# A change to a kernel

A Trainium2 kernel in raw Bass for eight cores. Each change is traced through the code before it is run; then its result is given, and at the end why.

## The inputs

From the reference program:

~~~python
D_MODEL = 1024
BATCH = 1
SEQ = 1024
DEPTH = 1
DEC_BATCH = 8
DEC_SEQ = 1
PAST_LEN = 8192
PAGE_SIZE = 128
MIX_WIDTH = D_MODEL
MLSTM_WIDTH = MIX_WIDTH // 2
N_MLSTM_HEADS = 4
MLSTM_HEAD_DIM = MLSTM_WIDTH // N_MLSTM_HEADS
POOL_WIDTH = MIX_WIDTH - MLSTM_WIDTH
POOL_WINDOWS = (2, 4, 8, 16)
N_POOL_GROUPS = len(POOL_WINDOWS)
POOL_GROUP_DIM = POOL_WIDTH // N_POOL_GROUPS
POOL_BUF = max(POOL_WINDOWS) - 1
D_FF = -(-8 * D_MODEL // (3 * 256)) * 256
CHUNK = 128
IN_COLS = 4 * MLSTM_WIDTH + 2 * N_MLSTM_HEADS + POOL_WIDTH
EPS = 1e-6
kernel_name = "hymba_mlstm_multiscale_pool_decoder_step"
_drawn_inputs = setup_inputs
def setup_inputs(seed: int = 0) -> dict:
    key = jax.random.key(seed)
    ks = jax.random.split(key, 20)
    H, dh = N_MLSTM_HEADS, MLSTM_HEAD_DIM
    nrm = jax.random.normal
    f32 = jnp.float32
    b_i = 0.1 * nrm(ks[6], (DEPTH, H), f32)
    b_f = 3.0 + 0.5 * nrm(ks[7], (DEPTH, H), f32)
    return {
        "x_prompt": nrm(ks[0], (BATCH, SEQ, D_MODEL), f32),
        "x_sample": nrm(ks[1], (DEC_BATCH, DEC_SEQ, D_MODEL), f32),
        "state_mlstm_C": 0.05 * nrm(ks[2], (DEPTH, DEC_BATCH, H, dh, dh), f32),
        "state_mlstm_n": 0.5 * nrm(ks[3], (DEPTH, DEC_BATCH, H, dh), f32),
        "state_mlstm_m": nrm(ks[4], (DEPTH, DEC_BATCH, H), f32),
        "state_pool_buf": nrm(ks[5], (DEPTH, DEC_BATCH, POOL_BUF, POOL_WIDTH), f32),
        "g_mix": 1.0 + 0.05 * nrm(ks[8], (DEPTH, D_MODEL), f32),
        "w_in": nrm(ks[9], (DEPTH, D_MODEL, IN_COLS), f32) * D_MODEL ** -0.5,
        "b_gate": jnp.concatenate([b_i, b_f], axis=-1),
        "g_head": 1.0 + 0.05 * nrm(ks[10], (DEPTH, MLSTM_WIDTH), f32),
        "w_pool": nrm(ks[11], (DEPTH, N_POOL_GROUPS, POOL_GROUP_DIM, POOL_GROUP_DIM), f32) * POOL_GROUP_DIM ** -0.5,
        "pool_scale": 1.0 + 0.1 * nrm(ks[12], (DEPTH, POOL_WIDTH), f32),
        "w_out": nrm(ks[13], (DEPTH, MIX_WIDTH, D_MODEL), f32) * MIX_WIDTH ** -0.5,
        "g_ffn": 1.0 + 0.05 * nrm(ks[14], (DEPTH, D_MODEL), f32),
        "w_gate": nrm(ks[15], (DEPTH, D_MODEL, D_FF), f32) * D_MODEL ** -0.5,
        "w_up": nrm(ks[16], (DEPTH, D_MODEL, D_FF), f32) * D_MODEL ** -0.5,
        "w_down": nrm(ks[17], (DEPTH, D_FF, D_MODEL), f32) * D_FF ** -0.5,
        "g_final": 1.0 + 0.05 * nrm(ks[18], (D_MODEL,), f32),
    }
def setup_inputs(seed=0):
    import zlib
    import numpy as np
    out = dict(_drawn_inputs(seed))
    spreads = {}
    factors = {'g_head': 3.222}
    for name, (base, spread) in spreads.items():
        noise = np.random.default_rng([zlib.crc32(name.encode()), seed]).standard_normal(out[name].shape)
        drawn = base * np.exp(spread * noise) if base else spread * noise
        out[name] = __import__('jax').numpy.asarray(drawn.astype(out[name].dtype))
    for name, factor in factors.items():
        out[name] = (out[name] * factor).astype(out[name].dtype)
    return out
~~~

## The kernel

This version passes the check below. Parts that the changes do not touch are left out, as marked.

~~~python
from contextlib import ExitStack
import numpy as np
import concourse.bass as bass
import concourse.mybir as mybir
F32 = mybir.dt.float32
F32R = mybir.dt.float32r
ACT = mybir.ActivationFunctionType
ALU = mybir.AluOpType
AX = mybir.AxisListType
NCORES = 8
P = 128
T, D = 1024, 1024
KT = D // P
H = G = 4
W = H * P
BUF = 15
# ... lines 17 to 22 stand in the diff
SAMPLE = N - 1
CHUNK = slice(0, P)
EPS = 1e-6
NEG = -1e30
KSCALE = float(P) ** -0.5
# ... lines 28 to 31 left out
    out, at = {}, 0
# ... lines 33 to 37 left out
CONST, NCONST = spans(CONST_COLS)
J_KV, J_Q = 0, KT
# ... lines 40 to 44 left out
J_DOWN = J_GU + 2 * FT
DOWN_PARTS = ((0, 8), (8, 16), (16, FT))
NCH = J_DOWN + len(DOWN_PARTS) * KT
K1 = 2
NRING = 8
NMORE = (4, 7, 5)
NSLOT = NRING + sum(NMORE)
J_MORE = J_Q + NRING
# ... lines 53 to 67 stand in the diff
    "dve_pool": "pool_mean*4 s_win*4 s_pool_mean pooled s_kv s_C",
# ... lines 69 to 76 left out
def trunk_program():
    nc = bass.Bass("TRN2", target_bir_lowering=False)
    def inp(name, shape):
        return nc.dram_tensor(name, shape, F32, kind="ExternalInput").ap()
    def outp(name, shape):
        return nc.dram_tensor(name, shape, F32, kind="ExternalOutput").ap()
    x_own_d = inp("x_own", [P, KT, E])
# ... lines 84 to 90 stand in the diff
    w_out_d = inp("w_out", [KT, P, KT, P])
    w_gu_d = inp("w_gu", [2 * FT, P, KT, P])
# ... lines 93 to 103 left out
    at = [base]
    def place(name, shape, dt=F32):
        size = 4
        for n in shape[1:]:
            size *= n
        t = nc.alloc_sbuf_tensor_at(name, shape, dt, offset=at[0])
        at[0] += size + (-size) % 32
        return t
    vecs = place("vecs_sb", [P, NVEC])
    consts = place("consts_sb", [P, NCONST])
    ones = place("ones", [P, P])
    eps = place("eps", [P, 1])
    half = place("half", [P, H])
    x_own = place("x_own_sb", [P, KT, E])
# ... lines 118 to 132 stand in the diff
    lf_total = place("lf_total", [P, H])
    e_hist = place("e_hist", [P, HT, H])
    e_peak = place("e_peak", [P, H])
    w_hist = place("w_hist", [P, HT, H])
    top = place("top", [H, 2])
    m_diag = place("m_diag", [H, H])
    gi = place("gi", [H, 2, N])
    gf = place("gf", [H, 2, N])
    fabs = place("fabs", [H, N])
    b_row = place("b_row_sb", [H, P])
    m_row = place("m_row", [H, P])
    ib_row = place("ib_row", [H, P])
    r_row = place("r_row", [H, P])
    em_row = place("em_row", [H, P])
    g_row = place("g_row", [H, P])
    cols = place("cols", [P, 2, H])
# ... lines 149 to 152 left out
    s_bc = place("s_bc", [P, 3, H])
# ... lines 154 to 161 stand in the diff
    xh_mov = [place(f"xh_mov{i}", [P, 2, KT, P], F32R) for i in range(3)]
    hist_end = at[0]
    k_hist = place("k_hist", [P, HT, W])
    v_hist = place("v_hist", [P, HT, H, P + 1])
    sq = place("sq", [P, KT * E])
    assert at[0] <= nc.sbuf_top, (at[0], nc.sbuf_top)
    at[0] = kv_at
# ... lines 169 to 171 left out
    wt = place("wt", [P, H, P])
    pt = place("pt", [P, H, P])
    qg = place("qg", [P, H, P])
    k_tok = place("k_tok", [P, H, P])
    v_tok = place("v_tok", [P, H, P + 1])
# ... lines 177 to 180 left out
    s_kv = place("s_kv", [P, H, P])
# ... lines 182 to 190 left out
    at[0] = own_at
    hid_f = place("hid_f", [P, 2, N])
    sig = place("sig", [P, 2, N])
    hid = place("hid", [P, FT, N])
# ... lines 195 to 201 stand in the diff
    y_out = place("y_out", [P, KT, N])
    more.append(place("more_2", [P, NMORE[2], KT * P]))
    assert at[0] <= nc.sbuf_top
    slots = [ring[:, i] for i in range(NRING)] + [m[:, i] for m, n in zip(more, NMORE) for i in range(n)]
# ... lines 206 to 208 left out
    def rows(name, first, n):
        return vecs[first:first + n, VEC[name]]
    ident = consts[:, CONST["ident"]]
    before = consts[:, CONST["before"]]
# ... lines 213 to 217 left out
    with ExitStack() as ctx:
        def sem(name):
            return ctx.enter_context(nc.semaphore(name))
        ps = ctx.enter_context(nc.psum_tensor("ps", [P, 8, 512], F32))
        ev, step_value = {}, {}
# ... lines 223 to 229 left out
        def at(name, nth=0):
            return ev[name], step_value[name][nth - 1]
        vecs_in, consts_in, x_own_in, wg_in, C_in = (sem(n) for n in ("vecs_in", "consts_in", "x_own_in", "wg_in", "C_in"))
        xh_in = [sem(f"xh_in{i}") for i in range(3)]
# ... lines 234 to 244 stand in the diff
        gate_done, gu_done, gu_norm, sig_done, gu_prod, hid_done = (sem(n) for n in (
# ... lines 246 to 264 left out
        def chunk_dims(j):
            if j == J_POOL:
                return G
            if j >= J_DOWN:
                a, b = DOWN_PARTS[(j - J_DOWN) % len(DOWN_PARTS)]
                return b - a
            return KT
        def slot(j):
            return j % NRING if j < J_MORE else (NRING + j - J_MORE) % NSLOT
        def fill(j):
            if j < J_MORE:
                return j // NRING + 1
            rounds, i = divmod(NRING + j - J_MORE, NSLOT)
            return rounds + (J_MORE // NRING if i < NRING else 1)
# ... lines 279 to 285 stand in the diff
            return UNIT_BANK[n]
        def unit_cols(n):
# ... lines 288 to 305 stand in the diff
        def _(sp):
# ... lines 307 to 389 left out
        def _(pool):
            pool.memset(eps[:], EPS).then_inc(ev["ones_set"], 1)
# ... lines 392 to 398 stand in the diff
                pool.tensor_tensor(xh_mov[j % 3][:, 1, ks], xh_raw[:, j % 3, ks], xh_mov[j % 3][:, 0, ks].bitcast(F32),
                                   ALU.subtract).then_inc(xh_lo, 1)
# ... lines 401 to 408 left out
            pool.wait_ge(*at("own_xn_hi"))
            pool.tensor_tensor(xn_mov[:, :, 1, :], own_f[:, :, C0:E], xn_mov[:, :, 0, :].bitcast(F32), ALU.subtract)\
# ... lines 411 to 421 stand in the diff
            pool.wait_ge(*at("s_bc"))
# ... lines 423 to 440 left out
            pool.tensor_tensor(s_col[:, 9, :], s_col[:, 8, :], half[:], ALU.pow).then_inc(ev["s_rstd"], 1)
        @block.scalar
# ... lines 443 to 455 stand in the diff
                act.wait_ge(first_in[j], 16)
                act.activation(xh_mov[j][:, 0, 0:K1], xh_raw[:, j, 0:K1], ACT.Copy).then_inc(ev["first_hi"], 1)
            def hist_square(j):
                act.wait_ge(xh_in[j % 3], 16 * (j // 3 + 1))
                if j:
                    act.wait_ge(xh_ssq, j)
# ... lines 462 to 479 stand in the diff
            first_hi(1)
            hi(1)
            hist_hi(0)
# ... lines 483 to 489 stand in the diff
            hi(3)
# ... lines 491 to 498 left out
            act.activation(own_rstd[:], ps[:, 7, 0:E], ACT.Sqrt, bias=eps[:], scale=1.0 / D).then_inc(ev["own_std"], 1)
            hi(7)
# ... lines 501 to 532 stand in the diff
            act.activation(gabs[:], gabs[:], ACT.Exp, scale=-1.0).then_inc(ev["f_exp"], 1)
# ... lines 534 to 537 left out
            act.wait_ge(*at("r_row"))
            act.activation(g_row[:], r_row[:], ACT.Exp, bias=top[:, 1:2]).then_inc(ev["g_row"], 1)
# ... lines 540 to 548 stand in the diff
            act.wait_ge(*at("h_out"))
# ... lines 550 to 575 left out
        def _(dve):
# ... lines 577 to 580 left out
            def along(col, n):
                p, k = col.shape
                return col.rearrange("p (k a) -> p k a", a=1).to_broadcast([p, k, n])
# ... lines 584 to 594 left out
            def hist_sum(j):
                dve.wait_ge(xh_sq, j + 1)
# ... lines 597 to 624 stand in the diff
                    ins = dve.scalar_tensor_tensor(out=s_acc[:], in0=raw_chunk(k), scalar=xs, in1=s_acc[:], op0=ALU.mult,
                                                   op1=ALU.add)
                ins.then_inc(s_added, 1)
# ... lines 628 to 631 left out
            dve.tensor_tensor(wg_f[:], wg_raw[:], along(vec("g_mix"), 2 * H), ALU.mult).then_inc(ev["wg_scaled"], 1)
            lo(2)
# ... lines 634 to 641 stand in the diff
                              ALU.subtract).then_inc(ev["wg_lo"], 1)
            dve.wait_ge(*at("own_sq"))
            dve.tensor_reduce(own_rstd[:], sq_own.rearrange("p k t -> p t k"), AX.X, ALU.add).then_inc(ev["own_ssq"], 1)
# ... lines 645 to 647 left out
            dve.wait_ge(*at("own_std"))
# ... lines 649 to 695 stand in the diff
            dve.tensor_scalar(gf[:, 0, :], gf[:, 0, :], 0.0, None, ALU.min).then_inc(ev["row_min"], 1)
            dve.wait_ge(*at("row_min"))
            dve.wait_ge(*at("row_ln"))
            dve.tensor_tensor(gf[:, 0, :], gf[:, 0, :], fabs[:], ALU.subtract).then_inc(ev["row_lf"], 1)
            dve.wait_ge(*at("f_min"))
            dve.wait_ge(*at("f_ln"))
            dve.tensor_tensor(lf[:], lf[:], gabs[:], ALU.subtract).then_inc(ev["hist_lf"], 1)
            dve.wait_ge(*at("hist_lf"))
            dve.tensor_reduce(lf_total[:], lf[:].rearrange("p j h -> p h j"), AX.X, ALU.add).then_inc(ev["lf_sum"], 1)
            dve.wait_ge(*at("row_lf"))
            dve.tensor_tensor_scan(b_row[:], ones[0:H, :], f_own, 0.0, ALU.mult, ALU.add).then_inc(ev["b_scan"], 1)
            dve.wait_ge(*at("b_scan"))
            dve.tensor_tensor(ib_row[:], i_own, b_row[:], ALU.subtract).then_inc(ev["ib_row"], 1)
# ... lines 709 to 711 left out
            dve.tensor_copy(top[:, 1:2], ps[0:H, 6, TOTAL_COL:TOTAL_COL + 1]).then_inc(ev["hist_total"], 1)
            dve.wait_ge(*at("hist_e"))
            dve.tensor_reduce(e_peak[:], e_hist[:].rearrange("p j h -> p h j"), AX.X, ALU.max).then_inc(ev["e_max"], 1)
            dve.wait_ge(*at("e_turned"))
            dve.tensor_reduce(top[:, 0:1], ps[0:H, 6, 0:P], AX.X, ALU.max).then_inc(ev["e_top"], 1)
            dve.wait_ge(*at("e_top"))
            dve.wait_ge(*at("hist_total"))
            dve.tensor_tensor(top[:, 1:2], top[:, 1:2], top[:, 0:1], ALU.max).then_inc(ev["m_start"], 1)
            dve.wait_ge(*at("m_start"))
            dve.tensor_scalar(m_diag[:], ident[0:H, 0:H], top[:, 1:2], None, ALU.mult).then_inc(ev["m_diag"], 1)
            dve.tensor_tensor_scan(m_row[:], f_own, i_own, top[:, 1:2], ALU.add, ALU.max).then_inc(ev["m_scan"], 1)
            dve.wait_ge(*at("m_spread"))
# ... lines 724 to 729 stand in the diff
            dve.tensor_tensor(s_row[:, 1:2], s_row[:, 0:1], s_i, ALU.max).then_inc(ev["s_m"], 1)
            dve.wait_ge(*at("s_m"))
# ... lines 732 to 756 stand in the diff
# ... lines 757 to 763 left out
# ... lines 764 to 770 stand in the diff
# ... lines 771 to 825 left out
# ... lines 826 to 832 stand in the diff
            dve.tensor_tensor(C_s[:], C_s[:], s_kv[:], ALU.add).then_inc(ev["s_C"], 1)
# ... lines 834 to 890 left out
        def _(pe):
# ... lines 892 to 896 left out
            def own_gates():
                pe.wait_ge(*at("own_xn_lo"))
                pe.wait_ge(*at("wg_lo"))
                out = ps[0:96 + H, 7, 0:2 * N].rearrange("q (a t) -> q a t", a=2)
                for k in range(KT):
                    ins = pe.matmul(out, wg_row[:, k, :], xn_mov[:, k], start=k == 0, stop=k == KT - 1)
                ins.then_inc(ev["gates_done"], 1)
            def unit_begin(n):
# ... lines 905 to 911 stand in the diff
                    pe.wait_ge(*at("k_by_tok"))
            def own_unit(n):
# ... lines 914 to 919 left out
                if n == U_Q:
                    pe.wait_ge(*at("own_hn"))
# ... lines 922 to 927 stand in the diff
                        first, last = begin and i == 0, end and i == len(ks) - 1
                        if j < 2 and k == 0:
                            pe.wait_ge(*at("first_hi", j + 1))
                        elif j == HT:
                            pe.wait_ge(*at("own_xn_lo"))
                        elif j < 2 and k == K1 or j >= 2 and first:
# ... lines 934 to 976 stand in the diff
                    ins = pe.matmul(out[:, h * P:(h + 1) * P], ident[0:n, h:h + 1].to_broadcast([n, P]), rows_,
                                    start=True, stop=True)
                return ins
# ... lines 980 to 982 left out
            kv_tokens((0, 1), range(0, OWN_NORM_AFTER), end=False)
# ... lines 984 to 1022 stand in the diff
            for d in range(1, HT):
                pe.matmul(ps[:, 6, d * H:HT * H], ones[:], lf[:, 0:HT - d, :].rearrange("p j h -> p (j h)"),
# ... lines 1025 to 1038 stand in the diff
                ins = pe.matmul(ps[:, 6, h:h + 1], s_acc[:, h * P:(h + 1) * P], ones[:, 0:1], start=True, stop=True)
# ... lines 1040 to 1048 stand in the diff
            pe.wait_ge(*at("em_row"))
# ... lines 1050 to 1066 left out
                                    start=j == 0, stop=j == HT - 1)
# ... lines 1068 to 1074 stand in the diff
            pe.wait_ge(unit_evac, U_U)
# ... lines 1076 to 1093 left out
            for h in range(H):
# ... lines 1095 to 1101 stand in the diff
            own_unit(U_O + 3)
# ... lines 1103 to 1183 left out
def kernel(x_prompt, x_sample, state_mlstm_C, state_mlstm_n, state_mlstm_m, state_pool_buf, g_mix, w_in, b_gate, g_head,
# ... lines 1185 to 1187 left out
        return np.asarray(a, dtype=np.float32)
# ... lines 1189 to 1193 left out
    w = arr(w_in)[0]
# ... lines 1195 to 1201 stand in the diff
        "w_out": tiles(w_out[0]),
# ... lines 1203 to 1205 left out
    bias = arr(b_gate)[0]
    b_row = np.zeros((P, 1), np.float32)
    b_row[0:H, 0], b_row[32:32 + H, 0] = bias[0:H], bias[H:]
    i = np.arange(P)
    ident = np.eye(P, dtype=np.float32)
    before = (i[:, None] < i[None, :]).astype(np.float32)
# ... lines 1212 to 1248 left out
    def tokens(c):
        return res[c]["y"].transpose(2, 1, 0).reshape(N, D)
# ... lines 1251 to 1262 left out
    return tuple(np.ascontiguousarray(a) for a in (
        y_prompt, y_sample, C_prompt, n_prompt, m_prompt, buf_prompt, C_sample, n_sample, m_sample, buf_sample))
~~~

## The check

Each version is built for the chip and then run in the instruction-level simulator with its race detector on. The run must end, and the outputs must be finite and agree with the reference within bounds. A version can fail by a data race, a semaphore race, a deadlock, NaN or inf, wrong values, a read of memory that it has not written, or a refusal by the build. The simulator fills memory that was never written with NaN and refuses most reads of bytes that still belong to an earlier tile.

## Change 1, to the kernel above

~~~diff
--- before.py
+++ after.py
@@ -17,6 +17,8 @@
 WINDOWS = (2, 4, 8, 16)
 FT = 2816 // P
 HT = T // P - 1
+KV = 2 * W + 2 * H
+VG = W // 2 + H
 E = BUF + P + 1
 N = P + 1
 C0 = E - N
@@ -53,15 +55,15 @@
 U_Q, U_U, U_O, U_POOL = 0, H, 2 * H, 3 * H
 UNITS = 4 * H
 STEPS = {
-    "pool_set": "ones_set*2 half_set rows_zeroed v_ones first_lo*2 ubuf_first own_xn_lo",
+    "pool_set": "ones_set*2 half_set rows_zeroed first_lo*2 ubuf_first own_xn_lo",
     "pool_second": "v_tok_one s_decayed win1 win2 win3 win4 h_rstd s_rstd",
-    "act_norm": "first_hi*2 wg_hi*3 own_sq own_std own_xn_hi",
+    "act_norm": "first_hi*2 wg_hi*2 own_sq own_std own_xn_hi hist_std",
     "act_gates": "gates_rows row_abs row_exp row_ln f_abs f_exp f_ln hist_w g_row em_row s_exp",
     "act_heads": "k_by_tok w_exp h_squared",
     "act_roots": "ffn_std y_std",
-    "dve_norm": "wg_scaled wg_lo*3 own_ssq own_rstd own_xn own_hn",
-    "dve_gates": "rows_out row_sum*2 g_sum*2 g_scaled g_bias g_all f_min row_min row_lf hist_lf lf_sum b_scan ib_row hist_e "
-                 "hist_total e_max e_top m_start m_diag m_scan e_rel r_row",
+    "dve_norm": "wg_scaled wg_lo*2 own_ssq own_rstd own_xn own_hn hist_rstd hist_coef std_out",
+    "dve_gates": "rows_out row_sum*2 g_raw g_scaled g_bias g_all f_min row_min row_lf hist_lf lf_sum b_scan ib_row hist_e "
+                 "hist_total e_max e_top m_start m_diag m_scan e_rel r_row hist_wr",
     "dve_decode_gates": "s_f s_m s_args*3 s_diag",
     "dve_chunk": "v_by_tok s_k_out k_by_channel cols_out s_bc state_before exponent gend_out q_scaled weighed wv_out",
     "dve_heads": "den_neg den_max den_inv h_out ubuf_last s_ki s_nf s_n s_nq h_ssq h_mean",
@@ -84,7 +86,7 @@
     x_hist_d = inp("x_hist", [HT, P, KT, P])
     vecs_d = inp("vecs", [P, NVEC])
     consts_d = inp("consts", [P, NCONST])
-    w_kv_d = inp("w_kv", [KT, P, 2 * W])
+    w_kv_d = inp("w_kv", [KT, P, KV])
     w_g_d = inp("w_g", [P, KT, 2 * H])
     w_quo_d = inp("w_quo", [3 * H, P, KT, P])
     w_pool_d = inp("w_pool", [P, G, P])
@@ -118,15 +120,17 @@
     hn = place("hn", [P, KT, E])
     wg_raw = nc.alloc_sbuf_tensor_at("wg_raw", [P, KT, 2 * H], F32, offset=at[0])
     wg_f = nc.alloc_sbuf_tensor_at("wg_f", [P, KT, 2 * H], F32, offset=at[0] + KT * 2 * H * 4)
+    own_f = nc.alloc_sbuf_tensor_at("own_f", [P, KT, E], F32, offset=at[0] + 2 * KT * 2 * H * 4)
+    own_f_end = at[0] + 2 * KT * 2 * H * 4 + KT * E * 4
     k_fm = place("k_fm", [P, H, N])
-    s_acc = place("s_acc", [P, 2 * W])
-    ring = place("ring", [P, NRING, KT * P])
-    wg = place("wg", [P, KT, 4 * H], F32R)
+    s_acc = place("s_acc", [P, KV])
+    assert own_f_end <= at[0]
+    ring = place("ring", [P, NRING, KV])
     wg_row = place("wg_row", [P, KT, 96 + H], F32R)
-    g_rows = place("g_rows", [4 * H, P])
     own_rows = place("own_rows", [96 + H, N])
     own_rstd = place("own_rstd", [P, E])
     hist_rstd = place("hist_rstd", [P, 3, HT])
+    w_rel = place("w_rel", [P, HT, H])
     ghist = place("ghist", [P, HT, 2 * H])
     gabs = place("gabs", [P, HT, H])
     lf = place("lf", [P, HT, H])
@@ -154,8 +158,8 @@
     s_col = place("s_col", [P, 12, H])
     ubuf = place("ubuf", [P, G, BUF + 1])
     kv_at = at[0]
-    kv_hi = place("kv_hi", [P, KT, 2 * W], F32R)
-    kv_lo = place("kv_lo", [P, KT, 2 * W], F32R)
+    kv_hi = place("kv_hi", [P, KT, KV], F32R)
+    kv_lo = place("kv_lo", [P, KT, KV], F32R)
     own_at = at[0]
     xn_mov = place("xn_mov", [P, KT, 2, N], F32R)
     xh_raw = place("xh_raw", [P, 3, KT, P])
@@ -195,7 +199,6 @@
     more.append(place("more_1", [P, NMORE[1], KT * P]))
     assert at[0] <= hist_end
     at[0] = hist_end
-    own_f = nc.alloc_sbuf_tensor_at("own_f", [P, KT, E], F32, offset=hist_end)
     sq2 = place("sq2", [P, KT, N])
     rstd2 = place("rstd2", [P, N])
     y_g = place("y_g", [P, KT, N])
@@ -234,11 +237,10 @@
         first_in = [sem(f"first_in{i}") for i in range(2)]
         ring_in = [sem(f"ring_in{i}") for i in range(NSLOT)]
         stored = sem("stored")
-        xh_hi, xh_lo, xh_sq, xh_ssq, xh_sum, xh_std, xh_rstd, xh_scale = (sem(n) for n in (
-            "xh_hi", "xh_lo", "xh_sq", "xh_ssq", "xh_sum", "xh_std", "xh_rstd", "xh_scale"))
+        xh_hi, xh_lo, xh_sq, xh_ssq, xh_sum = (sem(n) for n in ("xh_hi", "xh_lo", "xh_sq", "xh_ssq", "xh_sum"))
         w_hi, w_lo = sem("w_hi"), sem("w_lo")
-        kv_done, gates_hist, gates_out, gates_turned, k_evac, v_evac, wv_pool, wv_dve = (sem(n) for n in (
-            "kv_done", "gates_hist", "gates_out", "gates_turned", "k_evac", "v_evac", "wv_pool", "wv_dve"))
+        kv_done, g_evac, k_evac, v_evac, wv_pool, wv_dve = (sem(n) for n in (
+            "kv_done", "g_evac", "k_evac", "v_evac", "wv_pool", "wv_dve"))
         unit_done, s_added, unit_evac, o_evac, pool_evac = (sem(n) for n in (
             "unit_done", "s_added", "unit_evac", "o_evac", "pool_evac"))
         out_done, resid, x_gained, x_sq = (sem(n) for n in ("out_done", "resid", "x_gained", "x_sq"))
@@ -279,7 +281,14 @@
         def chunk_in(j):
             return ring_in[slot(j)], 16 * fill(j)
         def raw_chunk(j):
-            return slots[slot(j)][:, 0:chunk_dims(j) * P]
+            return slots[slot(j)][:, 0:KV if j < J_Q else chunk_dims(j) * P]
+        def own_values(t):
+            return t.rearrange("p (a c) -> p a c", a=2)[:, :, 0:W // 2]
+        def hist_bank(j):
+            return 3 * (j % 2)
+        def hist_vg(j):
+            b = hist_bank(j)
+            return ps[:, b + 1:b + 3, 0:VG]
         def weights(j):
             return raw_chunk(j).rearrange("p (k n) -> p k n", n=P)
         def unit_bank(n):
@@ -288,18 +297,19 @@
             return E if U_U <= n < U_O else N
         def own(n):
             return x_own[:, n, C0:E]
-        UNIT_BANK = (5,) + (3, 2) * (U_POOL // 2 - 1) + (3, 7, 4, 2, 3)
+        K_BANK, V_BANK, WORK_BANK = 3, 4, 2
+        UNIT_BANK = (5,) + (4, 3) * (U_POOL // 2 - 1) + (4, 7, 2, 3, 4)
         GU_BANK = (0, 2, 4)
-        OUT_BANK = (7, 4, 2, 3) * 2
+        OUT_BANK = (7, 2, 3, 4) * 2
         FIRST_MORE = {J_MORE: ((kv_done, HT + 1), (xh_sq, HT)), J_MORE + NMORE[0] + NMORE[1]: (at("outer_done"), (xh_ssq, HT))}
         WARM_UP = 11
         OWN_NORM_AFTER = 5
         GATES_AFTER = 4
-        KV_BREAKS = (5, 7)
+        SUMS_AFTER = 4
+        OWN_BREAKS = (3, 5, 6)
         WV_POOL = (0, 1, 2)
         TOTAL_COL = 64
         SSQ_COL = 2 * N
-        GTOK_COL = 2 * P
         DOWN_BANK = (7, 0, 2, 3, 4, 5, 1, 7)
         block = ctx.enter_context(nc.Block())
         @block.sync
@@ -392,7 +402,6 @@
             pool.memset(ones[:], 1.0).then_inc(ev["ones_set"], 1)
             pool.memset(half[:], -0.5).then_inc(ev["half_set"], 1)
             pool.memset(wg_row[:].bitcast(F32), 0.0).then_inc(ev["rows_zeroed"], 1)
-            pool.memset(v_hist[:, :, :, P:P + 1], 1.0).then_inc(ev["v_ones"], 1)
             def hist_lo(j):
                 pool.wait_ge(xh_hi, j + 1)
                 ks = slice(K1 if j < 2 else 0, KT)
@@ -411,11 +420,12 @@
                 .then_inc(ev["own_xn_lo"], 1)
             for j in range(3, HT):
                 hist_lo(j)
-            pool.wait_ge(*at("hist_w"))
+            pool.wait_ge(*at("hist_wr"))
+            pool.wait_ge(*at("std_out"))
             for j in WV_POOL:
                 pool.wait_ge(v_evac, j + 1)
                 pool.tensor_tensor(v_hist[:, j], v_hist[:, j],
-                                   w_hist[:, j, :].rearrange("p (h a) -> p h a", a=1).to_broadcast([P, H, P + 1]),
+                                   w_rel[:, j, :].rearrange("p (h a) -> p h a", a=1).to_broadcast([P, H, P + 1]),
                                    ALU.mult).then_inc(wv_pool, 1)
             pool.wait_ge(kv_done, HT + 1)
             pool.memset(v_tok[:, :, P:P + 1], 1.0).then_inc(ev["v_tok_one"], 1)
@@ -443,13 +453,12 @@
         def _(act):
             def hi(j):
                 act.wait_ge(*chunk_in(j))
-                for cols_ in (slice(0, W), slice(W, 2 * W)) if j == 0 else (slice(0, 2 * W),):
+                for cols_ in (slice(0, W), slice(W, KV)) if j == 0 else (slice(0, KV),):
                     act.activation(kv_hi[:, j, cols_], raw_chunk(j)[:, cols_], ACT.Copy, scale=vec("g_mix", j)).then_inc(w_hi, 1)
             def hist_hi(j):
                 act.wait_ge(xh_in[j % 3], 16 * (j // 3 + 1))
                 if j >= 3:
                     act.wait_ge(kv_done, j - 2)
-                    act.wait_ge(gates_hist, j - 2)
                 ks = slice(K1 if j < 2 else 0, KT)
                 act.activation(xh_mov[j % 3][:, 0, ks], xh_raw[:, j % 3, ks], ACT.Copy).then_inc(xh_hi, 1)
             def first_hi(j):
@@ -462,18 +471,9 @@
                 else:
                     act.wait_ge(*at("own_ssq"))
                 act.activation(sq_h, xh_raw[:, j % 3], ACT.Square).then_inc(xh_sq, 1)
-            def hist_root(j):
-                act.wait_ge(xh_sum, j + 1)
-                act.activation(hist_rstd[:, 0, j:j + 1], ps[:, 7, SSQ_COL + j:SSQ_COL + j + 1], ACT.Sqrt, bias=eps[:], scale=1.0 / D)\
-                   .then_inc(xh_std, 1)
             def hist_keys(j):
                 act.wait_ge(kv_done, j + 1)
-                act.wait_ge(xh_scale, j + 1)
-                if j == 0:
-                    act.wait_ge(*at("own_hn"))
-                    act.wait_ge(*at("own_xn_lo"))
-                act.activation(k_hist[:, j], ps[:, 2 * (j % 3), :], ACT.Copy, scale=hist_rstd[:, 2, j:j + 1])\
-                   .then_inc(k_evac, 1)
+                act.activation(k_hist[:, j], ps[:, hist_bank(j), :], ACT.Copy).then_inc(k_evac, 1)
             first_hi(0)
             act.wait_ge(vecs_in, 16)
             hi(0)
@@ -483,7 +483,6 @@
             hist_hi(1)
             hi(2)
             act.wait_ge(*at("wg_scaled"))
-            act.activation(wg[:, :, 0:2 * H], wg_f[:], ACT.Copy).then_inc(ev["wg_hi"], 1)
             act.wait_ge(*at("rows_zeroed"))
             act.activation(wg_row[:, :, 0:H], wg_f[:, :, 0:H], ACT.Copy).then_inc(ev["wg_hi"], 1)
             act.activation(wg_row[:, :, 32:32 + H], wg_f[:, :, H:2 * H], ACT.Copy).then_inc(ev["wg_hi"], 1)
@@ -501,32 +500,37 @@
             hist_square(0)
             act.wait_ge(*at("own_xn"))
             act.activation(xn_mov[:, :, 0, :], own_f[:, :, C0:E], ACT.Copy).then_inc(ev["own_xn_hi"], 1)
-            for j in range(1, 3):
-                hist_square(j)
-            hist_root(0)
+            hist_keys(0)
+            hist_keys(1)
             hist_hi(3)
-            hist_keys(0)
-            hist_root(1)
-            hist_keys(1)
-            for j in range(3, HT):
-                hist_square(j)
-                hist_root(j - 1)
-                if j + 1 < HT:
-                    hist_hi(j + 1)
-                hist_keys(j - 1)
-                if j == GATES_AFTER + 1:
-                    act.wait_ge(*at("rows_out"))
-                    act.activation(gi[:, 0, :], own_rows[0:H], ACT.Identity, bias=rows("b_row", 0, H))
-                    act.activation(gf[:, 0, :], own_rows[32:32 + H], ACT.Identity, bias=rows("b_row", 32, H))
-                    act.activation(gi[:, 1, :], own_rows[64:64 + H], ACT.Copy)
-                    act.activation(gf[:, 1, :], own_rows[96:96 + H], ACT.Copy).then_inc(ev["gates_rows"], 1)
-            hist_root(HT - 1)
+            hist_square(1)
+            hist_square(2)
+            hist_hi(4)
+            hist_square(3)
+            hist_keys(2)
+            hist_hi(5)
+            hist_square(4)
+            hist_keys(3)
+            hist_hi(6)
+            hist_square(5)
+            hist_square(6)
+            hist_keys(4)
+            act.wait_ge(*at("rows_out"))
+            act.activation(gi[:, 0, :], own_rows[0:H], ACT.Identity, bias=rows("b_row", 0, H))
+            act.activation(gf[:, 0, :], own_rows[32:32 + H], ACT.Identity, bias=rows("b_row", 32, H))
+            act.activation(gi[:, 1, :], own_rows[64:64 + H], ACT.Copy)
+            act.activation(gf[:, 1, :], own_rows[96:96 + H], ACT.Copy).then_inc(ev["gates_rows"], 1)
+            hist_keys(5)
+            act.wait_ge(xh_sum, HT)
+            act.activation(hist_rstd[:, 0, :], ps[:, 7, SSQ_COL:SSQ_COL + HT], ACT.Sqrt, bias=eps[:], scale=1.0 / D)\
+               .then_inc(ev["hist_std"], 1)
             act.wait_ge(*at("row_sum"))
             act.activation(fabs[:], gf[:, 0, :], ACT.Abs).then_inc(ev["row_abs"], 1)
             act.wait_ge(*at("row_abs"))
             act.activation(fabs[:], fabs[:], ACT.Exp, scale=-1.0).then_inc(ev["row_exp"], 1)
             act.wait_ge(*at("row_exp"))
             act.activation(fabs[:], fabs[:], ACT.Ln, bias=ones[0:H, 0:1]).then_inc(ev["row_ln"], 1)
+            hist_keys(HT - 1)
             act.wait_ge(*at("g_all"))
             act.activation(gabs[:], ghist[:, :, H:2 * H], ACT.Abs).then_inc(ev["f_abs"], 1)
             act.wait_ge(*at("f_abs"))
@@ -540,9 +544,8 @@
             act.activation(em_row[:], m_row[:], ACT.Exp, scale=-1.0).then_inc(ev["em_row"], 1)
             act.wait_ge(*at("s_args"))
             act.activation(s_row[:, 2:5], s_row[:, 2:5], ACT.Exp).then_inc(ev["s_exp"], 1)
-            hist_keys(HT - 1)
             act.wait_ge(kv_done, HT + 1)
-            act.activation(k_tok[:], ps[:, 2 * (HT % 3), :].rearrange("p (h t) -> p h t", h=H), ACT.Copy, scale=KSCALE)\
+            act.activation(k_tok[:], ps[:, K_BANK, :].rearrange("p (h t) -> p h t", h=H), ACT.Copy, scale=KSCALE)\
                .then_inc(ev["k_by_tok"], 1)
             act.wait_ge(*at("exponent"))
             act.activation(wt[:], wt[:], ACT.Exp).then_inc(ev["w_exp"], 1)
@@ -597,28 +600,18 @@
                 if j >= 2:
                     dve.wait_ge(xh_sum, j - 1)
                 dve.tensor_reduce(hist_ssq[:, j % 2, :], sq_h.rearrange("p k t -> p t k"), AX.X, ALU.add).then_inc(xh_ssq, 1)
-            def gates_evac(j):
-                dve.wait_ge(gates_hist, j + 1)
-                if j:
-                    dve.wait_ge(gates_turned, j)
-                dve.tensor_reduce(g_rows[:], ps[0:4 * H, 6, 0:2 * P].rearrange("q (a t) -> q t a", a=2), AX.X, ALU.add)\
-                   .then_inc(gates_out, 1)
-            def hist_scale(j):
-                dve.wait_ge(xh_std, j + 1)
-                dve.reciprocal(hist_rstd[:, 1, j:j + 1], hist_rstd[:, 0, j:j + 1]).then_inc(xh_rstd, 1)
-                dve.wait_ge(xh_rstd, j + 1)
-                dve.tensor_scalar(hist_rstd[:, 2, j:j + 1], hist_rstd[:, 1, j:j + 1], KSCALE, None, ALU.mult)\
-                   .then_inc(xh_scale, 1)
+            def hist_gates(j):
+                dve.wait_ge(kv_done, j + 1)
+                dve.tensor_copy(ghist[:, j, :].rearrange("p (a h) -> p a h", a=2), hist_vg(j)[:, :, W // 2:VG]).then_inc(g_evac, 1)
             def hist_values(j):
                 dve.wait_ge(kv_done, j + 1)
-                if j == 0:
-                    dve.wait_ge(*at("own_xn_lo"))
-                dve.tensor_scalar(v_hist[:, j, :, 0:P], ps[:, 2 * (j % 3) + 1, :].rearrange("p (h t) -> p h t", h=H),
-                                  hist_rstd[:, 1, j:j + 1], None, ALU.mult).then_inc(v_evac, 1)
+                dve.tensor_copy(v_hist[:, j, :, 0:P].rearrange("p (a h) t -> p a h t", a=2),
+                                hist_vg(j)[:, :, 0:W // 2].rearrange("p a (h t) -> p a h t", t=P)).then_inc(v_evac, 1)
             def sample_product(k):
                 xs = hn[:, k, E - 1:E]
                 if k == 0:
                     dve.wait_ge(*at("own_hn"))
+                    dve.wait_ge(*at("own_xn_lo"))
                     ins = dve.tensor_scalar(s_acc[:], raw_chunk(k), xs, None, ALU.mult)
                 else:
                     dve.wait_ge(s_added, k)
@@ -634,8 +627,6 @@
             lo(3)
             lo(4)
             dve.wait_ge(*at("wg_hi"))
-            dve.tensor_tensor(wg[:, :, 2 * H:4 * H], wg_f[:], wg[:, :, 0:2 * H].bitcast(F32), ALU.subtract)\
-               .then_inc(ev["wg_lo"], 1)
             dve.tensor_tensor(wg_row[:, :, 64:64 + H], wg_f[:, :, 0:H], wg_row[:, :, 0:H].bitcast(F32), ALU.subtract)\
                .then_inc(ev["wg_lo"], 1)
             dve.tensor_tensor(wg_row[:, :, 96:96 + H], wg_f[:, :, H:2 * H], wg_row[:, :, 32:32 + H].bitcast(F32),
@@ -649,47 +640,45 @@
             dve.reciprocal(own_rstd[:], own_rstd[:]).then_inc(ev["own_rstd"], 1)
             dve.wait_ge(*at("own_rstd"))
             dve.tensor_tensor(own_f[:], x_own[:], across(own_rstd[:], KT), ALU.mult).then_inc(ev["own_xn"], 1)
-            hist_sum(0)
             dve.wait_ge(*at("own_xn"))
             dve.tensor_tensor(hn[:], own_f[:], along(vec("g_mix"), E), ALU.mult).then_inc(ev["own_hn"], 1)
+            hist_sum(0)
+            for j in range(2):
+                hist_gates(j)
+                hist_values(j)
             hist_sum(1)
-            gates_evac(0)
             hist_sum(2)
-            hist_scale(0)
-            hist_values(0)
-            gates_evac(1)
-            hist_scale(1)
-            hist_values(1)
+            for k in range(2):
+                sample_product(k)
             for j in range(3, HT):
                 hist_sum(j)
-                gates_evac(j - 1)
-                hist_scale(j - 1)
+                hist_gates(j - 1)
                 hist_values(j - 1)
-                for k in range(3 * (j - 3), min(3 * (j - 2), KT)):
+                for k in range(2 * (j - 2), min(2 * (j - 1), KT)):
                     sample_product(k)
                 if j == GATES_AFTER + 1:
                     dve.wait_ge(*at("gates_done"))
                     dve.tensor_reduce(own_rows[:], ps[0:96 + H, 7, 0:2 * N].rearrange("q (a t) -> q t a", a=2), AX.X, ALU.add)\
                        .then_inc(ev["rows_out"], 1)
-            gates_evac(HT - 1)
-            hist_scale(HT - 1)
             f_own, i_own = gf[:, 0, CHUNK], gi[:, 0, CHUNK]
             dve.wait_ge(*at("gates_rows"))
             dve.tensor_tensor(gi[:, 0, :], gi[:, 0, :], gi[:, 1, :], ALU.add).then_inc(ev["row_sum"], 1)
             dve.tensor_tensor(gf[:, 0, :], gf[:, 0, :], gf[:, 1, :], ALU.add).then_inc(ev["row_sum"], 1)
-            dve.wait_ge(gates_turned, HT)
+            dve.wait_ge(*at("hist_std"))
+            dve.reciprocal(hist_rstd[:, 1, :], hist_rstd[:, 0, :]).then_inc(ev["hist_rstd"], 1)
+            dve.wait_ge(*at("hist_rstd"))
+            dve.scalar_tensor_tensor(out=hist_rstd[:, 2, :], in0=hist_rstd[:, 1, :], scalar=KSCALE, in1=hist_rstd[:, 1, :],
+                                     op0=ALU.mult, op1=ALU.mult).then_inc(ev["hist_coef"], 1)
+            dve.tensor_copy(v_hist[:, :, :, P], along(hist_rstd[:, 0, :], H)).then_inc(ev["std_out"], 1)
+            hist_gates(HT - 1)
             dve.wait_ge(consts_in, 16)
-            g_ps = ps[:, 6, GTOK_COL:GTOK_COL + HT * 4 * H].rearrange("p (j q) -> p j q", j=HT)
-            dve.tensor_copy(ghist[:], g_ps[:, :, 0:2 * H]).then_inc(ev["g_sum"], 1)
-            dve.wait_ge(*at("g_sum", 1))
-            dve.tensor_tensor(ghist[:], ghist[:], g_ps[:, :, 2 * H:4 * H], ALU.add).then_inc(ev["g_sum"], 1)
-            dve.wait_ge(*at("g_sum"))
-            dve.wait_ge(xh_rstd, HT)
+            dve.wait_ge(g_evac, HT)
             dve.tensor_tensor(ghist[:], ghist[:], along(hist_rstd[:, 1, :], 2 * H), ALU.mult).then_inc(ev["g_scaled"], 1)
             dve.wait_ge(*at("g_scaled"))
             dve.tensor_tensor(ghist[:], ghist[:], across(vec("b_tok"), HT), ALU.add).then_inc(ev["g_bias"], 1)
             dve.wait_ge(*at("g_bias"))
             dve.tensor_tensor(ghist[:], ghist[:], pad, ALU.add).then_inc(ev["g_all"], 1)
+            hist_values(HT - 1)
             dve.wait_ge(*at("g_all"))
             dve.tensor_scalar(lf[:], ghist[:, :, H:2 * H], 0.0, None, ALU.min).then_inc(ev["f_min"], 1)
             dve.wait_ge(*at("row_abs"))
@@ -724,6 +713,9 @@
             dve.tensor_tensor(e_hist[:], e_hist[:], across(ps[:, 6, 0:H], HT), ALU.subtract).then_inc(ev["e_rel"], 1)
             dve.wait_ge(*at("m_scan"))
             dve.tensor_tensor(r_row[:], b_row[:], m_row[:], ALU.subtract).then_inc(ev["r_row"], 1)
+            dve.wait_ge(*at("hist_w"))
+            dve.wait_ge(*at("hist_coef"))
+            dve.tensor_tensor(w_rel[:], w_hist[:], along(hist_rstd[:, 2, :], H), ALU.mult).then_inc(ev["hist_wr"], 1)
             s_i, s_fg = gi[:, 0, SAMPLE:SAMPLE + 1], gf[:, 0, SAMPLE:SAMPLE + 1]
             dve.tensor_tensor(s_row[:, 0:1], s_fg, rows("m0", 0, H), ALU.add).then_inc(ev["s_f"], 1)
             dve.wait_ge(*at("s_f"))
@@ -732,25 +724,24 @@
             dve.tensor_tensor(s_row[:, 2:3], s_i, s_row[:, 1:2], ALU.subtract).then_inc(ev["s_args"], 1)
             dve.tensor_tensor(s_row[:, 3:4], s_row[:, 0:1], s_row[:, 1:2], ALU.subtract).then_inc(ev["s_args"], 1)
             dve.tensor_scalar(s_row[:, 4:5], s_row[:, 1:2], -1.0, None, ALU.mult).then_inc(ev["s_args"], 1)
-            hist_values(HT - 1)
-            dve.wait_ge(*at("hist_w"))
-            dve.wait_ge(*at("v_ones"))
+            dve.wait_ge(*at("std_out"))
+            dve.wait_ge(*at("hist_wr"))
             for j in range(HT):
                 if j not in WV_POOL:
                     dve.wait_ge(v_evac, j + 1)
-                    dve.tensor_tensor(v_hist[:, j], v_hist[:, j], along(w_hist[:, j, :], P + 1), ALU.mult)\
+                    dve.tensor_tensor(v_hist[:, j], v_hist[:, j], along(w_rel[:, j, :], P + 1), ALU.mult)\
                        .then_inc(wv_dve, 1)
             dve.wait_ge(*at("s_exp"))
             dve.tensor_tensor(s_diag[:], across(ident[0:H, 0:H], 3), along(s_row[:, 2:5], H), ALU.mult)\
                .then_inc(ev["s_diag"], 1)
             dve.wait_ge(kv_done, HT + 1)
-            dve.tensor_copy(v_tok[:, :, 0:P], ps[:, 2 * (HT % 3) + 1, :].rearrange("p (h t) -> p h t", h=H))\
+            dve.tensor_copy(v_tok[:, :, 0:P], ps[:, V_BANK, :].rearrange("p (h t) -> p h t", h=H))\
                .then_inc(ev["v_by_tok"], 1)
             dve.wait_ge(*at("s_k_sum"))
             dve.tensor_scalar(k_fm[:, :, SAMPLE], ps[:, 6, 0:H], KSCALE, None, ALU.mult).then_inc(ev["s_k_out"], 1)
             unit(U_Q)
             dve.wait_ge(*at("k_turned"))
-            dve.tensor_copy(k_fm[:, :, CHUNK], ps[:, 4, :].rearrange("p (h t) -> p h t", h=H)).then_inc(ev["k_by_channel"], 1)
+            dve.tensor_copy(k_fm[:, :, CHUNK], ps[:, WORK_BANK, :].rearrange("p (h t) -> p h t", h=H)).then_inc(ev["k_by_channel"], 1)
             unit(U_Q + 1)
             dve.wait_ge(*at("cols_turned"))
             dve.tensor_copy(cols[:].rearrange("p a h -> p (a h)"), ps[:, 6, 0:2 * H]).then_inc(ev["cols_out"], 1)
@@ -764,7 +755,7 @@
             dve.wait_ge(*at("r_spread"))
             dve.wait_ge(*at("cols_out"))
             for h in range(H):
-                ins = dve.scalar_tensor_tensor(out=wt[:, h, :], in0=ps[:, 4, h * P:(h + 1) * P], scalar=cols[:, 0, h:h + 1],
+                ins = dve.scalar_tensor_tensor(out=wt[:, h, :], in0=ps[:, WORK_BANK, h * P:(h + 1) * P], scalar=cols[:, 0, h:h + 1],
                                                in1=cap, op0=ALU.add, op1=ALU.min)
             ins.then_inc(ev["exponent"], 1)
             dve.wait_ge(*at("g_spread"))
@@ -826,7 +817,7 @@
             dve.wait_ge(*at("s_pool_mean"))
             dve.tensor_tensor(means[:], means[:], u_fm[:, :, C0:E], ALU.subtract).then_inc(ev["pooled"], 1)
             dve.wait_ge(*at("v_spread"))
-            dve.tensor_tensor(s_kv[:], ps[:, 4, :].rearrange("p (h t) -> p h t", h=H), along(s_col[:, 0, :], P), ALU.mult)\
+            dve.tensor_tensor(s_kv[:], ps[:, WORK_BANK, :].rearrange("p (h t) -> p h t", h=H), along(s_col[:, 0, :], P), ALU.mult)\
                .then_inc(ev["s_kv"], 1)
             dve.wait_ge(*at("s_kv"))
             dve.wait_ge(*at("s_decayed"))
@@ -905,7 +896,7 @@
                 if n >= 2:
                     pe.wait_ge(unit_evac, n - 1)
                 if n == U_Q:
-                    pe.wait_ge(v_evac, 6)
+                    pe.wait_ge(v_evac, HT - 1)
                 elif n == U_Q + 1:
                     pe.wait_ge(*at("v_by_tok"))
                 elif n == U_Q + 2:
@@ -922,6 +913,14 @@
                 plain(ps[:, unit_bank(n), 0:c], j, lambda k: hn[:, k, E - c:E], range(KT)).then_inc(unit_done, 1)
             def tokens(j, x, k):
                 return xn_mov[:, k, x, CHUNK] if j == HT else xh_mov[j % 3][:, x, k, :]
+            def kv_parts(j):
+                keys = lambda t: t[:, 0:W]
+                if j == HT:
+                    return ((ps[:, K_BANK, :], keys),
+                            (ps[:, V_BANK, :].rearrange("p (a c) -> p a c", a=2), lambda t: own_values(t[:, W:KV])))
+                b = hist_bank(j)
+                return ((ps[:, b, :], keys), (ps[:, b + 1, 0:VG], lambda t: t[:, W:W + VG]),
+                        (ps[:, b + 2, 0:VG], lambda t: t[:, W + VG:KV]))
             def kv_tokens(tiles, ks, begin=True, end=True):
                 for i, k in enumerate(ks):
                     for j in tiles:
@@ -934,43 +933,23 @@
                             pe.wait_ge(xh_lo, j + 1)
                         if j == 0 and k:
                             pe.wait_ge(w_hi, k + 2)
-                        if first:
-                            if j >= 3:
-                                pe.wait_ge(k_evac, j - 2)
-                                pe.wait_ge(v_evac, j - 2)
+                        if first and j >= 2:
+                            pe.wait_ge(k_evac, min(j, HT) - 1)
+                            pe.wait_ge(v_evac, min(j, HT) - 1)
                         for x, w in ((0, kv_hi), (1, kv_hi), (0, kv_lo)):
                             if j < 2 and k == 0 and x:
                                 pe.wait_ge(*at("first_lo", j + 1))
                             if j == 0 and w is kv_lo:
                                 pe.wait_ge(w_lo, k + 1)
-                            for half_ in range(2):
-                                if j == 0 and k == 0 and not x and w is kv_hi:
-                                    pe.wait_ge(w_hi, half_ + 1)
-                                ins = pe.matmul(ps[:, 2 * (j % 3) + half_, :], tokens(j, x, k),
-                                                w[:, k, half_ * W:(half_ + 1) * W],
+                            for part, (out, c) in enumerate(kv_parts(j)):
+                                if j == 0 and k == 0 and not x and w is kv_hi and part < 2:
+                                    pe.wait_ge(w_hi, part + 1)
+                                ins = pe.matmul(out, tokens(j, x, k), c(w[:, k]),
                                                 start=first and x == 0 and w is kv_hi, stop=last and w is kv_lo)
                         if last:
                             ins.then_inc(kv_done, 1)
-            def gate_tokens(j):
-                pe.wait_ge(xh_lo, j + 1)
-                if j == 0:
-                    pe.wait_ge(*at("wg_lo"))
-                if j:
-                    pe.wait_ge(gates_out, j)
-                out = ps[0:4 * H, 6, 0:2 * P].rearrange("q (a t) -> q a t", a=2)
-                for k in range(KT):
-                    ins = pe.matmul(out, wg[:, k, :], xh_mov[j % 3][:, :, k, :], start=k == 0, stop=k == KT - 1)
-                ins.then_inc(gates_hist, 1)
-            def turn_gates(j):
-                pe.wait_ge(gates_out, j + 1)
-                pe.wait_ge(consts_in, 16)
-                first = GTOK_COL + j * 4 * H
-                pe.transpose(ps[:, 6, first:first + 4 * H], g_rows[:], ident[0:4 * H, 0:4 * H])\
-                  .then_inc(gates_turned, 1)
             def sum_squares(j):
                 pe.wait_ge(xh_ssq, j + 1)
-                if j:
-                    pe.wait_ge(xh_std, j)
                 pe.matmul(ps[:, 7, SSQ_COL + j:SSQ_COL + j + 1], hist_ssq[:, j % 2, :], ones[:, 0:1], start=True, stop=True).then_inc(xh_sum, 1)
             def spread(out, rows_, n):
                 for h in range(n):
@@ -984,39 +963,20 @@
             pe.wait_ge(*at("own_ssq"))
             pe.matmul(ps[:, 7, 0:E], ones[:], own_rstd[:], start=True, stop=True).then_inc(ev["own_ssq_sum"], 1)
             kv_tokens((0, 1), range(OWN_NORM_AFTER, KT), begin=False)
-            gate_tokens(0)
-            kv_tokens((2,), range(0, 3), end=False)
-            pe.wait_ge(*at("own_std"))
-            turn_gates(0)
-            gate_tokens(1)
-            sum_squares(0)
-            kv_tokens((2,), range(3, 5), begin=False, end=False)
-            turn_gates(1)
-            gate_tokens(2)
-            sum_squares(1)
-            kv_tokens((2,), range(5, 7), begin=False, end=False)
-            sum_squares(2)
-            kv_tokens((2,), range(7, KT), begin=False)
-            for j in range(3, HT - 1):
-                if j != GATES_AFTER + 1:
-                    sum_squares(j)
-                kv_tokens((j,), range(0, 1), end=False)
-                turn_gates(j - 1)
-                gate_tokens(j)
-                kv_tokens((j,), range(1, KT), begin=False)
-                if j == GATES_AFTER:
-                    pe.wait_ge(xh_std, j + 1)
-                    own_gates()
+            for j in range(2, HT):
+                kv_tokens((j,), range(0, SUMS_AFTER), end=False)
+                if j == 2:
+                    pe.wait_ge(*at("own_std"))
                 elif j == GATES_AFTER + 1:
                     pe.wait_ge(*at("rows_out"))
-                    sum_squares(j)
-            j = HT - 1
-            turn_gates(j - 1)
-            gate_tokens(j)
-            sum_squares(j)
-            kv_tokens((j,), range(0, 1), end=False)
-            turn_gates(j)
-            kv_tokens((j,), range(1, KV_BREAKS[0]), begin=False, end=False)
+                sum_squares(j - 2)
+                if j == GATES_AFTER:
+                    own_gates()
+                if j == HT - 1:
+                    sum_squares(HT - 2)
+                    sum_squares(HT - 1)
+                kv_tokens((j,), range(SUMS_AFTER, KT), begin=False)
+            kv_tokens((HT,), range(0, OWN_BREAKS[0]), end=False)
             pe.wait_ge(*at("lf_sum"))
             pe.wait_ge(consts_in, 16)
             pe.matmul(ps[:, 6, 0:HT * H], before, lf[:].rearrange("p j h -> p (j h)"), start=True, stop=False)
@@ -1025,14 +985,14 @@
                           start=False, stop=d == HT - 1)
             pe.matmul(ps[0:H, 6, TOTAL_COL:TOTAL_COL + 1], lf_total[:], ones[:, 0:1], start=True, stop=True)\
               .then_inc(ev["prefix_done"], 1)
-            kv_tokens((j,), range(KV_BREAKS[0], KV_BREAKS[1]), begin=False, end=False)
+            kv_tokens((HT,), range(OWN_BREAKS[0], OWN_BREAKS[1]), begin=False, end=False)
             pe.wait_ge(*at("e_max"))
             pe.wait_ge(*at("hist_total"))
             pe.transpose(ps[0:H, 6, 0:P], e_peak[:], ident).then_inc(ev["e_turned"], 1)
-            kv_tokens((j,), range(KV_BREAKS[1], KT), begin=False)
+            kv_tokens((HT,), range(OWN_BREAKS[1], OWN_BREAKS[2]), begin=False, end=False)
             pe.wait_ge(*at("m_diag"))
             pe.matmul(ps[:, 6, 0:H], ones[0:H, :], m_diag[:], start=True, stop=True).then_inc(ev["m_spread"], 1)
-            kv_tokens((HT,), range(KT))
+            kv_tokens((HT,), range(OWN_BREAKS[2], KT), begin=False)
             pe.wait_ge(s_added, KT)
             pe.wait_ge(*at("e_rel"))
             for h in range(H):
@@ -1040,9 +1000,9 @@
             ins.then_inc(ev["s_k_sum"], 1)
             own_unit(U_Q)
             pe.wait_ge(*at("k_by_tok"))
-            pe.wait_ge(k_evac, 6)
+            pe.wait_ge(v_evac, HT)
             for h in range(H):
-                ins = pe.transpose(ps[:, 4, h * P:(h + 1) * P], k_tok[:, h, :], ident)
+                ins = pe.transpose(ps[:, WORK_BANK, h * P:(h + 1) * P], k_tok[:, h, :], ident)
             ins.then_inc(ev["k_turned"], 1)
             own_unit(U_Q + 1)
             pe.wait_ge(*at("ib_row"))
@@ -1068,7 +1028,7 @@
             ins.then_inc(ev["outer_done"], 1)
             pe.wait_ge(*at("k_by_channel"))
             pe.wait_ge(*at("r_row"))
-            spread(ps[:, 4, :], r_row[:], H).then_inc(ev["r_spread"], 1)
+            spread(ps[:, WORK_BANK, :], r_row[:], H).then_inc(ev["r_spread"], 1)
             pe.wait_ge(unit_evac, U_Q + 1)
             pe.wait_ge(*at("g_row"))
             spread(ps[:, 5, :], g_row[:], H).then_inc(ev["g_spread"], 1)
@@ -1095,7 +1055,8 @@
                 ins = pe.matmul(nv[:, h // 2, h % 2, :], k_tok[:, h, :], wv[:, h, :], start=True, stop=True)
             ins.then_inc(ev["outer_own"], 1)
             pe.wait_ge(*at("exponent"))
-            pe.matmul(ps[:, 4, :], ones[:], s_acc[:, W:2 * W], start=True, stop=True).then_inc(ev["v_spread"], 1)
+            pe.matmul(ps[:, WORK_BANK, :].rearrange("p (a c) -> p a c", a=2), ones[:], own_values(s_acc[:, W:KV]), start=True,
+                      stop=True).then_inc(ev["v_spread"], 1)
             own_unit(U_O + 2)
             pe.wait_ge(*at("s_nq"))
             pe.matmul(ps[:, 6, 0:H], ones[:], s_col[:, 3, :], start=True, stop=True).then_inc(ev["s_den"], 1)
@@ -1195,7 +1156,8 @@
     x = arr(x_prompt)[0]
     u_at = 4 * W + 2 * H
     shared = {
-        "w_kv": np.ascontiguousarray(w[:, W:3 * W].reshape(KT, P, 2 * W)),
+        "w_kv": np.concatenate([w[:, W:2 * W], w[:, 2 * W:5 * W // 2], w[:, 4 * W:4 * W + H], w[:, 5 * W // 2:3 * W],
+                                w[:, 4 * W + H:u_at]], axis=1).reshape(KT, P, KV),
         "w_g": np.ascontiguousarray(w[:, 4 * W:u_at].reshape(KT, P, 2 * H).transpose(1, 0, 2)),
         "w_quo": np.concatenate([tiles(w[:, 0:W]), tiles(w[:, u_at:]), tiles(w[:, 3 * W:4 * W])]),
         "w_pool": np.ascontiguousarray(arr(w_pool)[0].transpose(1, 0, 2)),
~~~

### Trace

1. The diff, in order.
 - Constants: `KV = 2*W + 2*H` = 1032, `VG = W//2 + H` = 260.
 - STEPS: drops `v_ones` and `g_sum*2`, cuts `wg_hi` and `wg_lo` to two, adds `hist_std`, `hist_rstd`, `hist_coef`, `std_out`, `hist_wr`, `g_raw`.
 - DRAM input `w_kv` and, in SBUF, `s_acc`, `ring`, `kv_hi`, `kv_lo` widen to KV; `own_f` moves to lie over `k_fm`/`s_acc`; `wg` and `g_rows` go; `w_rel` is new.
 - Semaphores: `xh_std`, `xh_rstd`, `xh_scale`, `gates_*` go; `g_evac` is new.
 - PSUM: history tiles use banks 0-2 or 3-5, the own tile uses 3 and 4, and the work bank becomes 2; the unit and out bank lists are permuted.
 - Pool: multiplies by `w_rel`, after two new waits.
 - ACT: raw key copies, one root over all seven tiles, new order of squares.
 - DVE: `hist_gates`, raw values, new loop order, coefficients.
 - PE: `kv_parts`, no separate gate matmuls for the history tiles, `sum_squares` delayed by two tiles.
 - Host: columns of `w_kv` regrouped.

2. Layout of the columns. The host joins 512 keys, 256 values, 4 input gates, 256 values, 4 forget gates: 512 + 260 + 260 = 1032. `t[:, W:W + VG]` is 512:772 and `t[:, W + VG:KV]` is 772:1032. In each bank, columns 0:256 are values and 256:260 are gates, as `hist_gates` reads them. For the own tile, `own_values(t[:, W:KV])` takes 256 of each 260, and the matmul writes 512 fp32, one bank. Shapes agree.

3. History banks. For j = 0..6 `hist_bank` is 0,3,0,3,0,3,0. Does tile 2 overwrite tile 0 too early? `pe.wait_ge(k_evac, min(j, HT) - 1)` gives 1 at j=2, 5 at j=6 (tile 4) and 6 for the own tile (tile 5), and `v_evac` likewise. The gate copy precedes the value copy on DVE, a strict FIFO according to the Trainium skill's PSUM page. `U_Q` takes bank 5 after `v_evac` 6, so tile 5 has left it. The work bank 2 waits `v_evac` 7, so tile 6 has left it. Bank 4 then waits `v_by_tok`. These close.

4. `own_f` over `s_acc`. `sample_product(0)` writes `s_acc` after `own_hn` and `own_xn_lo`; the readers of `own_f` printed are `own_hn` on DVE, `own_xn_hi` on ACT and the Pool subtract that increments `own_xn_lo` and itself waits `own_xn_hi`. Closed by the added `dve.wait_ge(*at("own_xn_lo"))`.

5. Scaling. Raw keys k' and values v' carry no rstd. `hist_coef` is KSCALE·rstd²; `w_rel` multiplies it by the weight, giving k·v correctly. The ones column holds std, and std·rstd²·KSCALE = rstd·KSCALE, which is right for the normaliser. `std_out` is waited before either multiplier. Closed.

6. Now the waits of the square sums, since `sum_squares` moved. PE runs
 `for j in range(2, HT): kv_tokens((j,), range(0, SUMS_AFTER), end=False)`, then the branch, then `sum_squares(j - 2)`. Each call increments `xh_sum` once. So `xh_sum` becomes 1 at PE j=2, 2 at j=3, 3 at j=4, 4 at j=5.
 On DVE, `hist_sum(j)` has `if j >= 2: dve.wait_ge(xh_sum, j - 1)`, guarding `hist_ssq[:, j % 2, :]`.
 - `hist_sum(2)` needs 1: PE j=2, after `own_std`, which precedes it on ACT. PE's part of tile 2 needs `v_evac` 1, and `hist_values(0)` stands before `hist_sum(2)`. Satisfied.
 - `hist_sum(3)` needs 2: PE j=3, whose tile needs `k_evac` 2 and `v_evac` 2; `hist_values(1)` and `hist_keys(1)` come earlier. Satisfied.
 - `hist_sum(4)` needs 3: PE j=4, `sum_squares(2)`, whose `xh_ssq` 3 came from `hist_sum(2)`; `v_evac` 3 came from DVE's j=3 trip. Satisfied.
 - `hist_sum(5)` needs 4: PE j=5, `sum_squares(3)`.

7. What stands before `sum_squares(3)` on PE? With `GATES_AFTER = 4`, the branch `elif j == GATES_AFTER + 1:` is taken at j=5: `pe.wait_ge(*at("rows_out"))`. Its purpose is to keep PE from writing bank 7 while DVE reads the own gate rows there. Who increments `rows_out`, and when? It is one step, in DVE's `for j in range(3, HT)` under `if j == GATES_AFTER + 1`, hence the j=5 trip. That trip begins with `hist_sum(j)`, then `hist_gates(4)`, `hist_values(4)`, and sample products 6 and 7, before `dve.wait_ge(*at("gates_done"))` and the reduce into `own_rows`.

 So DVE waits in `hist_sum(5)` for `xh_sum` ≥ 4; PE holds 3 and issues the fourth only after `rows_out`; DVE issues `rows_out` only after that `hist_sum(5)`.

8. Can anything else give the fourth increment? The only `xh_sum` increment printed is in `sum_squares`. Its other calls, `HT - 2` and `HT - 1`, are under `j == HT - 1`, after PE's j=5 trip. `own_gates()` at j=4 increments only `gates_done`. Each queue takes its own waits in program order, so neither engine can pass. The removed code called `sum_squares(4)` on trip j=4, before `own_gates()`, so `xh_sum` was 5 there and `hist_sum(5)` could proceed to `rows_out`; delaying the sums by two tiles takes that away. The cycle holds on every schedule.

9. Remaining places. Is ACT part of it? `hist_square(5)` needs `xh_ssq` 5, from `hist_sum(4)`, which completes; `hist_square(6)` then waits for `xh_ssq` 6 and never gets it. ACT is a victim. `gates_rows` waits `rows_out` as well. In bank 7, `own_gates` starts after `sum_squares(2)` and uses columns 0:258, while the sums start at 258; `first_mm` clears bits and leaves data, according to the Trainium skill's PSUM page, so finished sums survive. Bank permutations in the units, the work bank and `OUT_BANK` are consistent in the printed lines; lines 1050 to 1066 are left out.

10. Forecast: the layout, scaling and bank reuse hold in the printed lines, but DVE's `hist_sum(5)` and PE's wait on `rows_out` at j=5 wait for each other. This comes before any output is stored and does not depend on timing, so the version is expected to hang.

Verdict before the run: it deadlocks (chance of passing: 2 in 100).

### Result

The version deadlocked.

~~~text
DeadlockException: Deadlock detected!
simulate(): machine quiescent with 5 timeline(s) still parked — deadlock:
  Core 0: PE waits for DVE, DVE waits for PE.
  Core 0: PE is stuck at I-1595 (EventSemaphore, just before kernel.py:953): dve_gates (Sem107) is 0 and must be >= 1. DVE I-738 (TensorReduce, kernel.py:661) would add 1, but comes 11 instructions after I-727, where DVE is stuck; 22 more instructions would add to it.
  Core 0: DVE is stuck at I-727 (EventSemaphore, just before kernel.py:602): xh_sum (Sem157) is 3 and must be >= 4. PE I-1597 (Matmult, kernel.py:953) would add 1, but comes 2 instructions after I-1595, where PE is stuck; 3 more instructions would add to it.
  Core 0: PL is stuck at I-375 (EventSemaphore, just before kernel.py:427): dve_gates (Sem107) is 0 and must be >= 24. DVE I-738 (TensorReduce, kernel.py:661) would add 1, but comes 11 instructions after I-727, where DVE is stuck; 22 more instructions would add to it. What has yet to be added would bring it only to 23.
  Core 0: ACT is stuck at I-480 (EventSemaphore, just before kernel.py:473): xh_ssq (Sem156) is 5 and must be >= 6. DVE I-728 (TensorReduce, kernel.py:602) would add 1, but comes 1 instruction after I-727, where DVE is stuck; 1 more instruction would add to it.
  Core 0: SP is stuck at I-171 (EventSemaphore, just before kernel.py:346): s_added (Sem167) is 6 and must be >= 7. DVE I-734 (TensorScalarPtr, kernel.py:618) would add 1, but comes 7 instructions after I-727, where DVE is stuck; 1 more instruction would add to it.
~~~

## Trying a fix

Step 7 found it: PE holds `xh_sum` at 3 until `rows_out`; DVE needs 4 in `hist_sum(5)` first. The Pool line shows a second slip: `g_raw` makes `hist_wr` value 24, but nothing increments it, so `dve_gates` ends at 23. Reduce before `hist_sum(5)` and drop `g_raw`.

~~~diff
--- before.py
+++ after.py
@@ -63,5 +63,5 @@
     "act_roots": "ffn_std y_std",
     "dve_norm": "wg_scaled wg_lo*2 own_ssq own_rstd own_xn own_hn hist_rstd hist_coef std_out",
-    "dve_gates": "rows_out row_sum*2 g_raw g_scaled g_bias g_all f_min row_min row_lf hist_lf lf_sum b_scan ib_row hist_e "
+    "dve_gates": "rows_out row_sum*2 g_scaled g_bias g_all f_min row_min row_lf hist_lf lf_sum b_scan ib_row hist_e "
                  "hist_total e_max e_top m_start m_diag m_scan e_rel r_row hist_wr",
     "dve_decode_gates": "s_f s_m s_args*3 s_diag",
@@ -652,4 +652,8 @@
                 sample_product(k)
             for j in range(3, HT):
+                if j == GATES_AFTER + 1:
+                    dve.wait_ge(*at("gates_done"))
+                    dve.tensor_reduce(own_rows[:], ps[0:96 + H, 7, 0:2 * N].rearrange("q (a t) -> q t a", a=2), AX.X, ALU.add)\
+                       .then_inc(ev["rows_out"], 1)
                 hist_sum(j)
                 hist_gates(j - 1)
@@ -657,8 +661,4 @@
                 for k in range(2 * (j - 2), min(2 * (j - 1), KT)):
                     sample_product(k)
-                if j == GATES_AFTER + 1:
-                    dve.wait_ge(*at("gates_done"))
-                    dve.tensor_reduce(own_rows[:], ps[0:96 + H, 7, 0:2 * N].rearrange("q (a t) -> q t a", a=2), AX.X, ALU.add)\
-                       .then_inc(ev["rows_out"], 1)
             f_own, i_own = gf[:, 0, CHUNK], gi[:, 0, CHUNK]
             dve.wait_ge(*at("gates_rows"))
~~~

`gates_done` needs only PE's j=4 trip, and PE reaches `rows_out` with `v_evac` 4 from DVE's j=4 trip, so the cycle is gone and bank 7 stays guarded. Without `g_raw` the 23 `dve_gates` increments match its names in order. The tail has not yet run with the new banks; left-out lines there are the remaining risk. Chance of passing: 80 in 100.

The patched version passed the check.

The check passed: with both edits the program runs to its end with right values and no race reported; the patched version was not run on a chip. No run tested either edit alone. The full change stays. DVE now waits for `gates_done` before `hist_sum(5)`, tile 4's evacuation and the last sample products. Issuing `sum_squares(3)` once in PE's trip 4, before `own_gates()`, could serve instead (not run). The in-order match of names and increments in the forecast includes `hist_e`, whose increment is left out.

## Why change 1 failed

The deciding rule, from the code and the message: a queue stopped at a wait cannot issue its later increment. The old order protected these lines, since PE issued the sum that DVE needed before the wait that depended on DVE.

The second hang has its own rule: each name in STEPS raises the value asked for every later name of that semaphore, so a name without an increment leaves the later waits one short. Before the change, `g_sum*2` stood there with two increments. A chip would hang too; the Trainium skill's hang page lists unsatisfiable semaphore waits as a cause.

The trace in hindsight. Steps 6 to 8 decided the forecast, and the message bears out both of their counts. It also confirms step 9 on ACT as a victim.

One omission: step 1 lists `g_raw` among the added steps, and no later step asks who increments it. That name alone would have stopped DVE at its wait for `g_scaled`, which asks for 5 where the increments give 4. The patched version removes it. Step 9's bank remark rests on the printed lines; the passing run found no fault in the banks.

To carry over. When a change delays the increments that a producer queue gives, walk both queues to each wait between them and compare the count held with the count asked. When a list of step names sets semaphore values, find the increment for each added name.
